# A change to a kernel

A Trainium2 kernel in raw Bass. Each change is traced through the code before it is run; then its result is given, and at the end why.

## The inputs

From the reference program:

~~~python
D_MODEL = 1024
BATCH = 1
SEQ = 512
DEPTH = 2
DEC_BATCH = 8
DEC_SEQ = 1
PAST_LEN = 4096
PAGE_SIZE = 128
N_MIX_LAYERS = (DEPTH + 1) // 2
N_CONV_LAYERS = DEPTH // 2
A_HEADS = 8
A_KV_HEADS = 2
A_GROUP = A_HEADS // A_KV_HEADS
A_HEAD_DIM = 64
WINDOW = 128
REL_BUCKETS = 32
REL_MAX_DIST = 128
B_HEADS = 4
B_DK = 64
B_DV = 128
B_CONV = 4
MLSTM_CHUNK = 64
FORGET_BIAS_LO = 3.0
FORGET_BIAS_HI = 6.0
C_WIDTH = D_MODEL
C_KERNEL = 31
N_GROUPS = 4
EXPERTS_PER_GROUP = 8
N_EXPERTS = N_GROUPS * EXPERTS_PER_GROUP
TOP_K = 2
EXPERT_FF = D_MODEL // 2
EXPERT_BLOCK = 128
EPS = 1e-6
A_Q = A_HEADS * A_HEAD_DIM
A_KV = A_KV_HEADS * A_HEAD_DIM
B_QK = B_HEADS * B_DK
B_V = B_HEADS * B_DV
MIX_WIDTH = A_Q + B_V
IN_COLS = A_Q + 2 * A_KV + 2 * B_QK + B_V + 2 * B_HEADS + B_V
SPLITS = (A_Q, A_Q + A_KV, A_Q + 2 * A_KV, A_Q + 2 * A_KV + 2 * B_QK,
          A_Q + 2 * A_KV + 2 * B_QK + B_V, A_Q + 2 * A_KV + 2 * B_QK + B_V + 2 * B_HEADS)
~~~

The reference program's inputs, by name, type and shape:

~~~text
x_prompt: float32 [1, 512, 1024]
x_sample: float32 [8, 1, 1024]
cache_win_k: float32 [1, 8, 128, 2, 64]
cache_win_v: float32 [1, 8, 128, 2, 64]
state_mlstm_c: float32 [1, 8, 4, 64, 128]
state_mlstm_n: float32 [1, 8, 4, 64]
state_mlstm_m: float32 [1, 8, 4]
state_mlstm_conv: float32 [1, 8, 3, 512]
state_conv: float32 [1, 8, 30, 1024]
norm_mix: float32 [2, 1024]
norm_ffn: float32 [2, 1024]
norm_final: float32 [1024]
rel_bias_table: float32 [32, 8]
w_in_mix: float32 [1, 1024, 2312]
b_mlstm_gates: float32 [1, 8]
w_mlstm_qk_conv: float32 [1, 4, 512]
attn_sinks: float32 [1, 8]
g_mlstm_norm: float32 [1, 512]
w_out_mix: float32 [1, 1024, 1024]
w_pw1: float32 [1, 1024, 2048]
b_pw1: float32 [1, 2048]
w_dw: float32 [1, 31, 1024]
b_dw: float32 [1, 1024]
ln_conv_g: float32 [1, 1024]
ln_conv_b: float32 [1, 1024]
w_pw2: float32 [1, 1024, 1024]
b_pw2: float32 [1, 1024]
w_router_group: float32 [2, 1024, 4]
b_router_group: float32 [2, 4]
w_router_expert: float32 [2, 4, 1024, 8]
b_router_expert: float32 [2, 4, 8]
w_expert_gate: float32 [2, 32, 1024, 512]
w_expert_up: float32 [2, 32, 1024, 512]
w_expert_down: float32 [2, 32, 512, 1024]
~~~

## The kernel

This version passes the check below. Parts that the changes do not touch are left out, as marked.

~~~python
import concourse.bass as bass
from concourse import mybir
from contextlib import ExitStack
import numpy as np
D = 1024
KT = D // 128
NP_, NS_ = 512, 8
TT = NP_ // 128
NT = TT + 1
TOK = NP_ + NS_
AH, AKV, HD, WIN = 8, 2, 64, 128
BH, DK, DV, CONV = 4, 64, 128, 4
VA = DV + 1
LCH = 128
CK = 31
NG, EG, NE, FF = 4, 8, 32, 512
# ... lines 17 to 61 left out
    c, at, out = constants(), 0, {}
# ... lines 63 to 66 left out
def build(nc, A, O):
# ... lines 68 to 70 left out
    AX = mybir.AxisListType.X
    ctx = ExitStack()
    with ctx:
# ... lines 74 to 100 left out
        X = sb("x", [128, NT, D])
# ... lines 102 to 105 left out
        P = ctx.enter_context(nc.psum_tensor("psum", [128, 8, 512], f32))
        SM = sb("small", [128, 256])
        def view(t, at, *dims):
            n = int(np.prod(dims))
# ... lines 110 to 118 left out
        ident, before, count_row, ones, part, samp = (const(n) for n in KEEP)
# ... lines 120 to 128 left out
        dve_seq, act_seq, pool_seq = sem("dve_seq"), sem("act_seq"), sem("pool_seq")
# ... lines 130 to 138 left out
        n_gain_in, n_squares, n_means, n_roots, n_h_ready, n_turned, n_copied = (
            sem(f"norm_{x}") for x in "gain_in squares means roots h_ready turned copied".split())
# ... lines 141 to 143 left out
        class Norm:
            def __init__(self, n, gain, HT, HN, G, JUNK, store, wait_x):
                self.n, self.gain, self.HT, self.HN, self.G, self.JUNK, self.store, self.wait_x = n, gain, HT, HN, G, JUNK, store, wait_x
# ... lines 147 to 151 left out
            def sp(self, sp):
                sp.dma_start(self.G, self.gain.rearrange("(a d) -> a d", a=1).to_broadcast((128, D))).then_inc(n_gain_in, 16)
# ... lines 154 to 168 left out
            def act_copies(self, act):
                for t in range(TT):
                    for j in range(2):
                        act.wait_ge(n_turned, self.at(2 * t + j + 1, HALVES))
                        nc.scalar.activation(self.HT[:, 4 * j:4 * j + 4, t * 128:(t + 1) * 128],
                                             P[:, (2 * t + j) % 4, :].rearrange("p (k n) -> p k n", k=4), ACT.Copy).then_inc(n_copied, 1)
                act.wait_ge(n_turned, self.at(HALVES, HALVES))
                nc.scalar.activation(self.HT[:, :, NP_:TOK], P[:, 0, 0:KT * NS_].rearrange("p (k n) -> p k n", k=KT), ACT.Copy).then_inc(n_copied, 1)
            def dve(self, dve, link):
# ... lines 178 to 183 left out
                for t in range(NT):
# ... lines 185 to 189 left out
                    nc.vector.scalar_tensor_tensor(out=self.HN[0:r, t % 2, :], in0=X[0:r, t, :], scalar=rr[0:r, t:t + 1],
                                                   in1=self.G[0:r, :], op0=ALU.mult, op1=ALU.mult).then_inc(n_h_ready, 1)
# ... lines 192 to 210 left out
        def carve(t, at, **parts):
            for n, dims in parts.items():
                M[n] = view(t, at, *dims)
                at += int(np.prod(dims))
# ... lines 215 to 235 left out
        names = """wqa_in wqk_in wva_in wg_in wv_in wog_in wo_in mc_in sink_in wc_in bg_in rel_in gmr_in cbuf_in rel_set line_made
# ... lines 237 to 242 left out
                   sm_ms sm_qn sog_made sog_scaled sm_ex2 sm_km sm_out wout wout_added""".split()
# ... lines 244 to 249 left out
        by_pool = "rel_in cbuf_in sink_in wc_in sinkc_in bg_in line_stored bias_in gmr_in m0_in cv_out c0_in sm_out".split()
# ... lines 251 to 559 left out
        def mixer_act(act):
# ... lines 561 to 565 left out
            cp = lambda o, i: nc.scalar.activation(o, i, ACT.Copy)
# ... lines 567 to 617 left out
            nc.scalar.activation(M["sg4"], M["qc"], ACT.Sigmoid).then_inc(E["conv_sig"], 1)
            for v in (M["sog"][:, 0:TT, :], M["sog"][0:NS_, TT, :]):
                last = nc.scalar.activation(v, v, ACT.Sigmoid)
# ... lines 621 to 630 left out
            link(nc.scalar.activation(M["ab"][0:BH, 0:NP_], M["ab"][0:BH, 0:NP_], ACT.Exp, scale=-1.0))
            nc.scalar.activation(M["ab"][0:BH, 0:NP_], M["ab"][0:BH, 0:NP_], ACT.Ln, bias=1.0).then_inc(E["lf_log"], 1)
            act.wait_ge(E["m_row"], 1)
            nc.scalar.activation(M["em"][0:BH, 0:NP_], M["cum"][0:BH, 0:NP_], ACT.Exp, scale=-1.0).then_inc(E["em_made"], 1)
            for c in range(TT):
                cs = slice(c * 128, (c + 1) * 128)
                last = nc.scalar.activation(M["ab"][0:BH, cs], M["mm"][0:BH, cs], ACT.Exp, scale=-1.0, bias=SM[0:BH, 40 + c:41 + c])
            last.then_inc(E["aw_made"], 1)
            for h in range(BH):
                act.wait_ge(E["dw_arg"], h + 1)
                nc.scalar.activation(M["dw"][:, h % 2, :], M["dw"][:, h % 2, :], ACT.Exp, scale=-1.0).then_inc(E["dw_exp"], 1)
# ... lines 642 to 648 left out
            link(nc.scalar.activation(SM[0:NS_, 68:72], SM[0:NS_, 68:72], ACT.Exp, scale=-1.0))
# ... lines 650 to 655 left out
        def mixer_dve(dve):
            link = Chain(dve, dve_seq)
# ... lines 658 to 697 left out
            def logits(i):
# ... lines 699 to 703 left out
                link(V.tensor_reduce(st[:, 0:2], L, AX, ALU.max))
# ... lines 705 to 742 left out
            link(V.tensor_reduce(mx, sc[0:AH], AX, ALU.max))
# ... lines 744 to 747 left out
            link(V.tensor_reduce(su, sc[0:AH], AX, ALU.add))
# ... lines 749 to 837 left out
            link(V.tensor_reduce(SM[:, 160:176], hs2, AX, ALU.add))
# ... lines 839 to 922 left out
        def carve_q(at, **parts):
            for n, dims in parts.items():
                Q[n] = view(AR, at, *dims)
                at += int(np.prod(dims))
# ... lines 927 to 964 left out
        class Pass:
# ... lines 966 to 1051 left out
            def copy_x(self, eng, e, before):
# ... lines 1053 to 1055 left out
                (nc.scalar.activation(dst, src, ACT.Copy) if bank else nc.vector.tensor_copy(dst, src)).then_inc(self.s[who], 1)
            def copy_y(self, eng, e, u, n, before):
# ... lines 1058 to 1062 left out
                (nc.scalar.activation(dst, src, ACT.Copy) if hf else nc.vector.tensor_copy(dst, src)).then_inc(self.s[who], 1)
            def sigmoid(self, act, e, u, before, first=False):
# ... lines 1065 to 1067 left out
                nc.scalar.activation(Q["sg"], P[:, 2, 0:FT * CAP], ACT.Sigmoid).then_inc(self.s["sig_made"], 1)
# ... lines 1069 to 1158 left out
        def moe_part(layer, final=False):
# ... lines 1160 to 1162 left out
            RE = {n: sem(n) for n in "logits g_arg g_exp w_arg w_exp picks ranks passes_made all_passed combined".split()}
# ... lines 1164 to 1166 left out
            if final:
                N4 = {n: sem("final_" + n) for n in "gain_in squares mean root made".split()}
# ... lines 1169 to 1246 left out
            def moe_dve(dve, layer):
                V = nc.vector
                link = Chain(dve, dve_seq)
                link.n = dve_links[0]
                moe_norm(layer).dve(dve, link)
                lg, m5, key, eq, oh1, oh2, rank = (Q[x] for x in "lg m5 key eq oh1 oh2 rank".split())
# ... lines 1253 to 1262 left out
                link(V.tensor_reduce(m5[:, 4, :], gl, AX, ALU.max))
                def pick(vals, top, n, out):
# ... lines 1265 to 1267 left out
                    link(V.tensor_reduce(m5[:, 9, :], k, AX, ALU.max))
# ... lines 1269 to 1273 left out
                split = lambda v: v.rearrange("p t (g e) -> p t g e", g=NG)
# ... lines 1275 to 1279 left out
                link(V.tensor_reduce(m5[:, 5, :], em, AX, ALU.max))
                pick(em, m5[:, 5, :], NE, oh1)
                link(V.scalar_tensor_tensor(out=em, in0=oh1, scalar=-BIG, in1=em, op0=ALU.mult, op1=ALU.add))
                link(V.tensor_reduce(m5[:, 6, :], em, AX, ALU.max))
                V.tensor_tensor(m5[:, 7, :], m5[:, 6, :], m5[:, 5, :], ALU.subtract).then_inc(RE["w_arg"], 1)
                pick(em, m5[:, 6, :], NE, oh2)
                link(V.tensor_scalar(oh1[:, TT, :], oh1[:, TT, :], samp, None, ALU.mult))
                link(V.tensor_scalar(oh2[:, TT, :], oh2[:, TT, :], samp, None, ALU.mult))
                V.tensor_tensor(key, oh1, oh2, ALU.add).then_inc(RE["picks"], 1)
                V.tensor_copy(VAL[:, :, :, 0], part.unsqueeze(2).to_broadcast((128, NT, NE)))
                for t in range(NT):
                    V.memset(VAL[:, t, :, 1], 128.0 * t)
                V.memset(VAL[:, :, :, 2], 1.0)
                V.tensor_scalar(VAL[:, :, :, 3], oh2, float(TOK), None, ALU.mult)
                dve.wait_ge(RE["ranks"], 1)
                dve.wait_ge(RE["picks"], 1)
                p5 = P[:, 5, 0:NT * NE].rearrange("p (t e) -> p t e", t=NT)
                link(V.scalar_tensor_tensor(out=rank, in0=p5, scalar=1.0, in1=key, op0=ALU.add, op1=ALU.mult))
                link(V.tensor_scalar(rank, rank, -1.0, None, ALU.add))
                link(V.tensor_reduce(m5[:, 10, 0:1], P[:, 5, NT * NE:(NT + 1) * NE], AX, ALU.max))
                link(V.tensor_scalar(key[:, 0, 0:PASSES - 1], count_row[:, 0:PASSES - 1], float(CAP), float(CAP), ALU.mult, ALU.add))
                link(V.tensor_scalar(key[:, 0, 0:PASSES - 1], key[:, 0, 0:PASSES - 1], m5[:, 10, 0:1], None, ALU.is_lt))
                link(V.tensor_reduce(m5[:, 10, 1:2], key[:, 0, 0:PASSES - 1], AX, ALU.add))
                V.tensor_copy(CNT[:, 0:1], m5[:, 10, 1:2]).then_inc(RE["passes_made"], 1)
                for t in (NT - 2, NT - 1):
                    dve.wait_ge(n_stored[t % 2], moe_norm(layer).at_store(t))
                main_pass.slots(dve, link, 0)
                dve.wait_ge(RE["g_exp"], 1)
                dve.wait_ge(RE["w_exp"], 1)
                link(V.tensor_reduce(m5[:, 8, :], ge, AX, ALU.add))
                link(V.reciprocal(m5[:, 8, :], m5[:, 8, :]))
                link(V.tensor_scalar(m5[:, 9, :], m5[:, 7, :], 1.0, None, ALU.add))
                link(V.reciprocal(m5[:, 9, :], m5[:, 9, :]))
                link(V.tensor_tensor(m5[:, 8, :], m5[:, 8, :], m5[:, 9, :], ALU.mult))
                link(V.tensor_tensor(m5[:, 9, :], m5[:, 8, :], m5[:, 7, :], ALU.mult))
                main_pass.middle(dve, 0, main_pass.hidden)
                def again(b):
                    dve.wait_ge(main_pass.s["pass_done"], 1)
                    dve.wait_ge(more_pass.s["pass_done"], b + 1)
                    V.tensor_scalar(rank, rank, -float(CAP), None, ALU.add).then_inc(more_pass.s["fallen"], 1)
                    dve.wait_ge(more_pass.s["fallen"], more_pass.at("fallen", 1, b))
                    more_pass.slots(dve, MoreLink(dve, b), b)
                    more_pass.middle(dve, b, more_pass.hidden)
                more(dve, layer, again)
                for t in range(NT):
                    r = rows(t)
                    for k in range(2):
                        n_on = t // 3 + 1
                        dve.wait_ge(y_in[3 * k + t % 3], 16 * n_on)
                        ins = V.scalar_tensor_tensor(out=X[0:r, t, :], in0=(Q["yb"] if k else Q["xg"])[0:r, t % 3, :], scalar=m5[0:r, 8 + k, t:t + 1], in1=X[0:r, t, :],
                                                     op0=ALU.mult, op1=ALU.add)
                        if k == 0:
                            link(ins)
                    ins.then_inc(RE["combined"], 1)
                if final:
                    dve.wait_ge(N4["squares"], 1)
                    V.tensor_scalar(fms, fss, 1.0 / D, EPS, ALU.mult, ALU.add).then_inc(N4["mean"], 1)
                    dve.wait_ge(N4["root"], 1)
                    link(V.reciprocal(frr, frt))
                    dve.wait_ge(N4["gain_in"], 16)
                    for t in range(NT):
                        r = rows(t)
                        V.scalar_tensor_tensor(out=X[0:r, t, :], in0=X[0:r, t, :], scalar=frr[0:r, t:t + 1], in1=G_[0:r, :], op0=ALU.mult, op1=ALU.mult).then_inc(N4["made"], 1)
                dve_links[0] = link.n
            class MoreLink:
                def __init__(self, eng, b):
                    self.eng, self.b, self.n = eng, b, 0
                def __call__(self, ins):
                    self.n += 1
                    ins.then_inc(more_pass.s["step"], 1)
                    self.eng.wait_ge(more_pass.s["step"], more_pass.at("step", self.n, self.b))
            with nc.Block() as block:
                @block.sync
                def _(sp):
                    moe_sp(sp, layer)
                @block.gpsimd
                def _(pool):
                    moe_pool(pool, layer)
                @block.scalar
                def _(act):
                    moe_act(act, layer)
                @block.tensor
                def _(pe):
                    moe_pe(pe, layer)
                @block.vector
                def _(dve):
# ... lines 1366 to 1372 stand in the diff
            for n, dims in parts.items():
                C[n] = view(t, at, *dims)
                at += int(np.prod(dims))
            return at
        NV = CK + 5
        W1 = view(R, 0, KT, 2 * D)
        W2 = view(R, KT * 2 * D, KT, D)
        endc = carve_c(R, KT * 3 * D, y=(CT, TOK), diag=(CT, TAPS_PE, 128), strows=(2, D), prod=(NS_, CT, ROW0))
# ... lines 1381 to 1386 stand in the diff
        C["stat"] = C["prod"].rearrange("p a b c -> p (a b c)")[:, 0:4 * 128].rearrange("p (b a n) -> p b a n", b=2, a=2)
        endc = carve_c(AR, 0, ht=(KT, TOK), ext=(CT, ROW0 + NP_), gain=(D,), vec=(CT, NV), us=(CT, NS_), ys=(CT, NS_))
        assert endc <= 10240, endc
        C["hn"] = C["ext"].rearrange("p a b -> p (a b)")[:, 0:2 * D].rearrange("p (a d) -> p a d", a=2)
        C["b2"] = C["gain"]
        C["pout"] = C["ht"].rearrange("p a b -> p (a b)")[:, 0:D]
        C["sout"] = C["ht"].rearrange("p a b -> p (a b)")[:, D:2 * D]
        C["gs"] = C["sig"][:, 0, 0:CT * NS_].rearrange("p (c b) -> p c b", c=CT)
        def conv_part():
# ... lines 1396 to 1402 stand in the diff
            tap = lambda c, j: vec[:, c, j:j + 1]
            bdw, lng, lnb, ba, bg = (vec[:, :, CK + i] for i in range(5))
            HALF = D // 2
            st_conv = A["state_conv"][0]
            def cols(t):
                return slice(t * 128, t * 128 + rows(t))
            with nc.Block() as block:
                @block.gpsimd
                def _(pool):
                    G = nc.gpsimd
                    out_dma(pool, O["s_conv"][0, :, 0:CK - 2, :], st_conv[:, 1:CK - 1, :])
                    pool.wait_ge(n_turned, 3 * HALVES)
                    G.memset(C["ext"][:, :, 0:ROW0], 0.0).then_inc(F["pad_set"], 1)
                    pool.wait_ge(F["vec_copied"], 1)
                    for c in range(CT):
                        G.tensor_tensor(C["diag"][:, c], ident.unsqueeze(1).to_broadcast((128, TAPS_PE, 128)),
                                        vec[:, c, CK - TAPS_PE:CK].unsqueeze(2).to_broadcast((128, TAPS_PE, 128)), ALU.mult).then_inc(F["diag_made"], 1)
                    pool.wait_ge(n_h_ready, 3 * NT)
                    pool.wait_ge(F["b2_in"], 16)
# ... lines 1422 to 1427 stand in the diff
                    pool.wait_ge(out_pool, stores["pool"])
                @block.sync
                def _(sp):
                    norm.sp(sp)
                    V_ = C["vrows"]
                    sp.dma_start(V_[0:CK, :], A["w_dw"][0]).then_inc(F["vec_in"], 16)
                    for i, n in enumerate(("b_dw", "ln_conv_g", "ln_conv_b")):
                        sp.dma_start(V_[CK + i:CK + i + 1, :], A[n]).then_inc(F["vec_in"], 16)
                    sp.dma_start(V_[CK + 3:CK + 5, :], A["b_pw1"][0].rearrange("(a d) -> a d", a=2)).then_inc(F["vec_in"], 16)
                    for hf, n in enumerate(("w1a_in", "w1b_in")):
                        for g in range(2):
                            cs = slice(g * D + hf * HALF, g * D + (hf + 1) * HALF)
                            sp.dma_start(W1[:, :, cs], w1[:, :, cs]).then_inc(F[n], 16)
                        if hf == 0:
                            for j in range(2):
                                sp.dma_start(C["strows"][0:4 * ROW0, j, :], st_conv[4 * j:4 * j + 4].rearrange("b k c -> (b k) c")).then_inc(F["st_in"], 16)
                    sp.dma_start(W2, A["w_pw2"][0].rearrange("(k p) n -> p k n", p=128)).then_inc(F["w2_in"], 16)
                    sp.wait_ge(n_h_ready, 3 * NT)
                    sp.dma_start(C["b2"], A["b_pw2"].to_broadcast((128, D))).then_inc(F["b2_in"], 16)
                    sp.wait_ge(F["glu_done"], CT)
                    load_weights(sp, 1, 0, 0, weight_in, lambda i: None)
                    load_weights(sp, 1, 1, 1, weight_in, lambda i: None, (0,))
                    sp.wait_ge(F["biased"], NT)
                    sp.wait_ge(F["pw_done"], 2 * NT)
                    load_router(sp, 1)
                @block.tensor
                def _(pe):
                    norm.pe(pe)
                    pe.wait_ge(F["vec_in"], 16 * 5)
                    for c in range(CT):
                        last = nc.tensor.transpose(P[:, 4, c * NV:(c + 1) * NV], C["vrows"][0:NV, c * 128:(c + 1) * 128], ident[0:NV, 0:NV])
                    last.then_inc(F["vec_turned"], 1)
                    HT = C["ht"]
                    pe.wait_ge(n_copied, 3 * HALVES)
                    pe.wait_ge(F["vec_copied"], 1)
                    def glu(c):
                        if c % 4 == 0:
                            pe.wait_ge(F["w1b_in" if c else "w1a_in"], 32)
                        if c >= 2:
                            pe.wait_ge(F["u_made"], c - 1)
                        for g in range(2):
                            for k in range(KT):
                                w = W1[:, k, g * D + c * 128:g * D + (c + 1) * 128]
                                nc.tensor.matmul(P[:, 4, g * 64 + c * NS_:g * 64 + (c + 1) * NS_], w, HT[:, k, NP_:TOK], start=(k == 0), stop=(k == KT - 1))
                            for k in range(KT):
                                w = W1[:, k, g * D + c * 128:g * D + (c + 1) * 128]
                                last = nc.tensor.matmul(P[:, 2 * (c % 2) + g, :], w, HT[:, k, 0:NP_], start=(k == 0), stop=(k == KT - 1))
                        last.then_inc(F["glu_done"], 1)
                    def taps(c):
                        pe.wait_ge(F["u_made"], c + 1)
                        pe.wait_ge(F["diag_made"], c + 1)
                        if c == 0:
                            pe.wait_ge(F["st_used"], CT // 2)
                            pe.wait_ge(F["pad_set"], 1)
                        if c >= 2:
                            pe.wait_ge(F["taps_used"], c - 1)
                        for j in range(TAPS_PE):
                            at = CK - TAPS_PE + j
                            last = nc.tensor.matmul(P[:, 5 + c % 2, :], C["diag"][:, c, j, :], C["ext"][:, c, at:at + NP_], start=(j == 0), stop=(j == TAPS_PE - 1))
                        last.then_inc(F["taps_done"], 1)
                    glu(0)
                    pe.wait_ge(F["st_in"], 32)
                    for i in range(CT // 2):
                        if i == 3:
                            pe.wait_ge(F["st_used"], 1)
                        for c in (2 * i, 2 * i + 1):
                            for j in range(2):
                                last = nc.tensor.transpose(P[:, 5 + i % 3, (2 * (c % 2) + j) * 120:(2 * (c % 2) + j + 1) * 120],
                                                           C["strows"][0:120, j, c * 128:(c + 1) * 128], ident[0:120, 0:120])
                        last.then_inc(F["st_turned"], 1)
                    glu(1)
                    for p in range(1, CT // 2):
                        glu(2 * p)
                        glu(2 * p + 1)
                        taps(2 * p - 2)
                        taps(2 * p - 1)
                    taps(CT - 2)
                    taps(CT - 1)
                    pe.wait_ge(F["us_made"], 1)
                    pe.wait_ge(F["u_made"], CT)
                    for c in range(CT):
                        nc.tensor.transpose(P[0:ROW0, c // 4, (c % 4) * 128:(c % 4 + 1) * 128], C["ext"][:, c, NP_:NP_ + ROW0], ident)
                        last = nc.tensor.transpose(P[0:NS_, 2 + c // 4, (c % 4) * 128:(c % 4 + 1) * 128], C["us"][:, c, :], ident)
                    last.then_inc(F["out_turned"], 1)
# ... lines 1512 to 1518 stand in the diff
                            pe.wait_ge(F["centred"], t - 1)
                        for k in range(CT):
                            last = nc.tensor.matmul(P[:, t % 2, 0:rows(t)], ones, C["y"][:, k, cols(t)], start=(k == 0), stop=(k == CT - 1))
                        last.then_inc(F["mean_done"], 1)
                    def variance(t):
                        pe.wait_ge(F["squared"], t + 1)
                        if t >= 2:
                            pe.wait_ge(F["var_made"], t - 1)
                        for k in range(CT):
                            last = nc.tensor.matmul(P[:, 2 + t % 2, 0:rows(t)], ones, C["sq"][:, t % 2, k, 0:rows(t)], start=(k == 0), stop=(k == CT - 1))
                        last.then_inc(F["var_done"], 1)
                    def project(t):
                        r = rows(t)
                        pe.wait_ge(F["z_made"], t + 1)
                        for hf in range(2):
                            g = 2 * t + hf
                            if g == 0:
                                pe.wait_ge(F["w2_in"], 16)
                                pe.wait_ge(F["taps_used"], CT)
                            if g >= 4:
                                pe.wait_ge(F["pw_added"], g - 3)
                            for k in range(CT):
                                last = nc.tensor.matmul(P[0:r, 4 + g % 4, :], C["y"][:, k, cols(t)], W2[:, k, hf * 512:(hf + 1) * 512], start=(k == 0), stop=(k == CT - 1))
                            last.then_inc(F["pw_done"], 1)
                    mean(0)
                    mean(1)
                    variance(0)
                    for t in range(NT):
                        if t + 2 < NT:
                            mean(t + 2)
                        if t + 1 < NT:
                            variance(t + 1)
                        project(t)
                @block.scalar
                def _(act):
                    link = Chain(act, act_seq)
                    link.n = act_links[0]
                    norm.act(act, link)
# ... lines 1557 to 1569 stand in the diff
                        last = nc.scalar.activation(C["sout"][0:NS_, j * 512:(j + 1) * 512], P[0:NS_, 2 + j, :], ACT.Copy)
                    last.then_inc(F["out_copied"], 1)
                    for t in range(NT):
                        act.wait_ge(F["centred"], t + 1)
                        if t >= 2:
                            act.wait_ge(F["var_done"], t - 1)
                        nc.scalar.activation(C["sq"][:, t % 2, :, 0:rows(t)], C["y"][:, :, cols(t)], ACT.Square).then_inc(F["squared"], 1)
                        act.wait_ge(F["var_made"], t + 1)
                        st = C["stat"][:, t % 2, 1, 0:rows(t)]
                        nc.scalar.activation(st, st, ACT.Sqrt).then_inc(F["rooted"], 1)
                        act.wait_ge(F["arg_made"], t + 1)
                        if t >= 2:
                            act.wait_ge(F["z_made"], t - 1)
                        nc.scalar.activation(C["sw"][:, t % 2, :, 0:rows(t)], C["y"][:, :, cols(t)], ACT.Sigmoid).then_inc(F["swish_sig"], 1)
                    act_links[0] = link.n
                @block.vector
                def _(dve):
                    V = nc.vector
                    link = Chain(dve, dve_seq)
                    link.n = dve_links[0]
                    norm.dve(dve, link)
                    dve.wait_ge(F["vec_turned"], 1)
                    V.tensor_copy(vec, P[:, 4, 0:CT * NV].rearrange("p (c v) -> p c v", c=CT)).then_inc(F["vec_copied"], 1)
                    dve.wait_ge(F["vec_copied"], 1)
                    for i in range(CT // 2):
                        dve.wait_ge(F["st_turned"], i + 1)
                        for c in (2 * i, 2 * i + 1):
                            src = P[:, 5 + i % 3, (c % 2) * 240:(c % 2) * 240 + 240].rearrange("p (b k) -> p b k", b=NS_)
                            last = V.tensor_tensor(C["prod"][:, :, c, :], src, vec[:, c, 0:ROW0].unsqueeze(1).to_broadcast((128, NS_, ROW0)), ALU.mult)
# ... lines 1599 to 1614 stand in the diff
                                    ins = V.tensor_scalar(y, src, tap(x, 0), bdw[:, x:x + 1], ALU.mult, ALU.add)
                                else:
                                    ins = V.scalar_tensor_tensor(out=y, in0=src, scalar=tap(x, j), in1=y, op0=ALU.mult, op1=ALU.add)
                                link.n += 1
# ... lines 1619 to 1628 stand in the diff
                    pair_taps(0)
# ... lines 1630 to 1636 stand in the diff
                            bc = lambda v: v.unsqueeze(2).to_broadcast((128, CT, NS_))
                            dve.wait_ge(F["u_made"], CT)
                            p4 = P[:, 4, 0:128].rearrange("p (g c b) -> p g c b", g=2, c=CT)
                            V.tensor_tensor(us, p4[:, 0], bc(ba), ALU.add)
                            V.tensor_tensor(gs, p4[:, 1], bc(bg), ALU.add).then_inc(F["us_arg"], 1)
                            dve.wait_ge(F["us_sig"], 1)
                            V.tensor_tensor(us, us, gs, ALU.mult).then_inc(F["us_made"], 1)
                            dve.wait_ge(F["us_made"], 1)
                            link(V.tensor_tensor(gs, us, bc(vec[:, :, CK - 1]), ALU.mult))
                            link(V.tensor_tensor(ys, ys, gs, ALU.add))
# ... lines 1647 to 1653 stand in the diff
                        dve.wait_ge(F["mean_done"], t + 1)
                        link(V.tensor_scalar(st[:, 0, 0:r], P[:, t % 2, 0:r], 1.0 / D, None, ALU.mult))
                        V.tensor_tensor(y, y, st[:, 0, 0:r].unsqueeze(1).to_broadcast((128, CT, r)), ALU.subtract).then_inc(F["centred"], 1)
                    def scale(t):
                        r, st = rows(t), C["stat"][:, t % 2]
                        y = C["y"][:, :, cols(t)]
                        dve.wait_ge(F["var_done"], t + 1)
                        V.tensor_scalar(st[:, 1, 0:r], P[:, 2 + t % 2, 0:r], 1.0 / D, EPS, ALU.mult, ALU.add).then_inc(F["var_made"], 1)
                        dve.wait_ge(F["rooted"], t + 1)
                        link(V.reciprocal(st[:, 1, 0:r], st[:, 1, 0:r]))
                        link(V.tensor_tensor(y, y, st[:, 1, 0:r].unsqueeze(1).to_broadcast((128, CT, r)), ALU.mult))
                        wide = lambda v: v.unsqueeze(2).to_broadcast((128, CT, r))
                        link(V.tensor_tensor(y, y, wide(lng), ALU.mult))
                        V.tensor_tensor(y, y, wide(lnb), ALU.add).then_inc(F["arg_made"], 1)
                    def swish(t):
                        y = C["y"][:, :, cols(t)]
                        dve.wait_ge(F["swish_sig"], t + 1)
                        V.tensor_tensor(y, y, C["sw"][:, t % 2, :, 0:rows(t)], ALU.mult).then_inc(F["z_made"], 1)
                    def residual(g):
                        t, hf, r = g // 2, g % 2, rows(g // 2)
                        if hf == 0:
                            dve.wait_ge(F["biased"], t + 1)
                        dve.wait_ge(F["pw_done"], g + 1)
                        x = X[0:r, t, hf * 512:(hf + 1) * 512]
                        V.tensor_tensor(x, x, P[0:r, 4 + g % 4, :], ALU.add).then_inc(F["pw_added"], 1)
                    centre(0)
                    for t in range(NT):
                        if t + 1 < NT:
                            centre(t + 1)
                        scale(t)
                        swish(t)
                        if t >= 1:
                            residual(2 * t - 2)
                            residual(2 * t - 1)
                    residual(2 * TT)
                    residual(2 * TT + 1)
                    dve_links[0] = link.n
            part_ends()
        with nc.Block() as block:
            @block.gpsimd
            def _(pool):
                mixer_pool(pool)
            @block.sync
            def _(sp):
                mixer_sp(sp)
                sp.wait_ge(E["wout"], 2 * NT)
                sp.wait_ge(E["sm_out"], 64)
                sp.wait_ge(out_pool, stores["pool"])
                load_router(sp, 0)
                load_weights(sp, 0, 0, 0, weight_in, lambda i: None)
            @block.scalar
            def _(act):
                act_links[0] = mixer_act(act)
            @block.tensor
            def _(pe):
                mixer_pe(pe)
            @block.vector
            def _(dve):
                dve_links[0] = mixer_dve(dve)
        part_ends()
        moe_part(0)
        conv_part()
        moe_part(1, final=True)
INS = ["x_prompt", "x_sample", "cache_win_k", "cache_win_v", "state_mlstm_c", "state_mlstm_n", "state_mlstm_m",
       "state_mlstm_conv", "state_conv", "norm_mix", "norm_ffn", "norm_final", "rel_bias_table", "w_in_mix",
       "b_mlstm_gates", "w_mlstm_qk_conv", "attn_sinks", "g_mlstm_norm", "w_out_mix", "w_pw1", "b_pw1", "w_dw", "b_dw",
       "ln_conv_g", "ln_conv_b", "w_pw2", "b_pw2", "w_router_group", "b_router_group", "w_router_expert",
       "b_router_expert", "w_expert_gate", "w_expert_up", "w_expert_down"]
OUTS = [("y_prompt", (1, NP_, D)), ("y_sample", (NS_, 1, D)),
        ("p_win_k", (1, 1, WIN, AKV, HD)), ("p_win_v", (1, 1, WIN, AKV, HD)), ("p_mlstm_c", (1, 1, BH, DK, DV)),
        ("p_mlstm_n", (1, 1, BH, DK)), ("p_mlstm_m", (1, 1, BH)), ("p_mlstm_conv", (1, 1, CONV - 1, 512)), ("p_conv", (1, 1, CK - 1, D)),
        ("s_win_k", (1, NS_, WIN, AKV, HD)), ("s_win_v", (1, NS_, WIN, AKV, HD)), ("s_mlstm_c", (1, NS_, BH, DK, DV)),
        ("s_mlstm_n", (1, NS_, BH, DK)), ("s_mlstm_m", (1, NS_, BH)), ("s_mlstm_conv", (1, NS_, CONV - 1, 512)),
        ("s_conv", (1, NS_, CK - 1, D))]
def kernel(**inputs):
    import concourse.bacc as bacc
    from concourse.bass_utils import run_bass_kernel_spmd
    nc = bacc.Bacc("TRN2", target_bir_lowering=False, num_devices=1)
    arrays, A, O = {}, {}, {}
    for name in INS:
# ... lines 1734 to 1746 left out
~~~

## The check

Each version is built for the chip and then run in the instruction-level simulator with its race detector on. The run must end, and the outputs must be finite and agree with the reference within bounds. A version can fail by a data race, a semaphore race, a deadlock, NaN or inf, wrong values, a read of memory that it has not written, or a refusal by the build. The simulator fills memory that was never written with NaN and refuses most reads of bytes that still belong to an earlier tile. The race detector takes semaphore waits and drains, with what follows from them, as order. Queue order serves between TensorE's matmuls and transposes, except in the row-tile case below; on another engine it does not order a compute instruction's write after an earlier compute instruction's read, whatever the distance. It also counts as data races, when nothing orders them, two engines on one PSUM bank and 32-partition quadrant, reads included; two matmuls from different row tiles of one tiling mode into one bank and quadrant; and two Pool instructions in which different Q7 cores both read or both write the same 16 partitions, the cores being counted from each operand's start partition. A wait on an engine's compute instruction covers its earlier compute instructions. Most reads of SBUF or PSUM bytes last written under another tensor's name are refused, padding included.

## Change 1, to the kernel above

~~~diff
--- before.py
+++ after.py
@@ -1366,7 +1366,8 @@
                     moe_dve(dve, layer)
             part_ends()
         CT = D // 128
-        TAPS_PE = 4
+        TAPS_PE, TAPS_POOL = 4, 7
+        TAPS_DVE = CK - TAPS_PE - TAPS_POOL
         ROW0 = CK - 1
         C = {}
         def carve_c(t, at, **parts):
@@ -1381,6 +1382,8 @@
         assert endc <= 3 * EXP, (endc, 3 * EXP)
         C["vrows"] = C["y"].rearrange("p a b -> p (a b)")[:, 0:D]
         C["sig"] = C["strows"]
+        C["term"] = C["prod"].rearrange("p a b c -> p (a b c)")[:, 0:3 * NP_].rearrange("p (a n) -> p a n", a=3)
+        C["acc"] = C["strows"][:, :, NP_:2 * NP_]
         flat = C["diag"].rearrange("p a b c -> p (a b c)")
         C["sq"] = flat[:, 0:2 * D].rearrange("p (b k n) -> p b k n", b=2, k=CT)
         C["sw"] = flat[:, 2 * D:4 * D].rearrange("p (b k n) -> p b k n", b=2, k=CT)
@@ -1396,7 +1399,7 @@
             part_begins()
             F = {n: sem("cv_" + n) for n in """vec_in st_in w1a_in w1b_in w2_in b2_in vec_turned vec_copied st_turned st_used pad_set
                  diag_made glu_done sig_made u_made us_arg us_sig us_made taps_done taps_used out_turned out_copied
-                 mean_done centred squared var_done var_made rooted arg_made swish_sig z_made pw_done pw_added biased ys_made""".split()}
+                 mean_done centred squared var_done var_made rooted arg_made swish_sig z_made pw_done pw_added biased ys_made ys_summed term_made term_used acc_used""".split()}
             norm = Norm(2, A["norm_mix"][1], C["ht"], C["hn"], C["gain"], AR[:, 0:D], False, lambda e, t: None)
             w1 = A["w_pw1"][0].rearrange("(k p) n -> p k n", p=128)
             vec = C["vec"]
@@ -1422,6 +1425,17 @@
                     for t in range(NT):
                         r = rows(t)
                         G.tensor_tensor(X[0:r, t, :], X[0:r, t, :], C["b2"][0:r, :], ALU.add).then_inc(F["biased"], 1)
+                    for c in range(CT):
+                        if c >= 2:
+                            pool.wait_ge(F["acc_used"], c - 1)
+                        acc = C["acc"][:, c % 2, :]
+                        for j in range(1, TAPS_POOL):
+                            m = c * TAPS_POOL + j
+                            pool.wait_ge(F["term_made"], m + 1)
+                            if j > 1:
+                                pool.wait_ge(F["term_used"], m)
+                            old = C["term"][:, (m - 1) % 3, :] if j == 1 else acc
+                            G.tensor_tensor(acc, old, C["term"][:, m % 3, :], ALU.add).then_inc(F["term_used"], 2 if j == 1 else 1)
                     pool.wait_ge(F["out_copied"], 1)
                     out_dma(pool, O["p_conv"][0, 0], C["pout"][0:ROW0, :])
                     out_dma(pool, O["s_conv"][0, :, CK - 2, :], C["sout"][0:NS_, :])
@@ -1512,7 +1526,7 @@
                     def mean(t):
                         if t == 0:
                             pe.wait_ge(F["out_copied"], 1)
-                            pe.wait_ge(F["taps_used"], CT)
+                            pe.wait_ge(F["acc_used"], CT)
                         if t == TT:
                             pe.wait_ge(F["ys_made"], 1)
                         if t >= 2:
@@ -1557,13 +1571,29 @@
                     norm.act_copies(act)
                     act.wait_ge(F["vec_copied"], 1)
                     act.wait_ge(F["st_turned"], CT // 2)
+                    def products(c):
+                        for j in range(TAPS_POOL):
+                            m = c * TAPS_POOL + j
+                            if j == 0:
+                                act.wait_ge(F["u_made"], c + 1)
+                            if m >= 3:
+                                act.wait_ge(F["term_used"], m - 2)
+                            at = TAPS_DVE + j
+                            nc.scalar.activation(C["term"][:, m % 3, :], C["ext"][:, c, at:at + NP_], ACT.Copy, scale=tap(c, at)).then_inc(F["term_made"], 1)
                     for c in range(CT):
                         act.wait_ge(F["glu_done"], c + 1)
                         if c >= 2:
                             act.wait_ge(F["u_made"], c - 1)
                         nc.scalar.activation(C["sig"][:, c % 2, 0:NP_], P[:, 2 * (c % 2) + 1, :], ACT.Sigmoid, bias=vec[:, c, CK + 4:CK + 5]).then_inc(F["sig_made"], 1)
-                    act.wait_ge(F["us_arg"], 1)
-                    nc.scalar.activation(C["gs"], C["gs"], ACT.Sigmoid).then_inc(F["us_sig"], 1)
+                        if c == 1:
+                            act.wait_ge(F["pad_set"], 1)
+                            act.wait_ge(F["ys_summed"], 1)
+                        if c == CT - 1:
+                            act.wait_ge(F["us_arg"], 1)
+                            nc.scalar.activation(C["gs"], C["gs"], ACT.Sigmoid).then_inc(F["us_sig"], 1)
+                        if c:
+                            products(c - 1)
+                    products(CT - 1)
                     act.wait_ge(F["out_turned"], 1)
                     for j in range(2):
                         nc.scalar.activation(C["pout"][0:ROW0, j * 512:(j + 1) * 512], P[0:ROW0, j, :], ACT.Copy)
@@ -1599,16 +1629,30 @@
                         last.then_inc(F["st_used"], 1)
                     dve.wait_ge(F["st_used"], CT // 2)
                     ys = C["ys"]
-                    link(V.tensor_reduce(ys.rearrange("p c b -> p b c"), C["prod"], AX, ALU.add))
+                    V.tensor_reduce(ys.rearrange("p c b -> p b c"), C["prod"], AX, ALU.add).then_inc(F["ys_summed"], 1)
+                    dve.wait_ge(F["ys_summed"], 1)
                     def glu(c):
                         if c == 0:
                             dve.wait_ge(n_turned, 3 * HALVES)
                         dve.wait_ge(F["sig_made"], c + 1)
                         V.scalar_tensor_tensor(out=C["ext"][:, c, ROW0:ROW0 + NP_], in0=P[:, 2 * (c % 2), :], scalar=vec[:, c, CK + 3:CK + 4], in1=C["sig"][:, c % 2, 0:NP_],
                                                op0=ALU.add, op1=ALU.mult).then_inc(F["u_made"], 1)
+                    def add_taps(c):
+                        for x in (c, c + 1):
+                            dve.wait_ge(F["taps_done"], x + 1)
+                            y = C["y"][:, x, 0:NP_]
+                            V.tensor_tensor(y, y, P[:, 5 + x % 2, :], ALU.add).then_inc(F["taps_used"], 1)
+                        for x in (c, c + 1):
+                            y = C["y"][:, x, 0:NP_]
+                            dve.wait_ge(F["taps_used"], x + 1)
+                            dve.wait_ge(F["term_used"], (x + 1) * TAPS_POOL)
+                            V.tensor_tensor(y, y, C["acc"][:, x % 2, :], ALU.add).then_inc(F["acc_used"], 1)
                     def pair_taps(c):
                         dve.wait_ge(F["u_made"], c + 2)
-                        for j in range(CK - TAPS_PE):
+                        for j in range(TAPS_DVE):
+                            if c and j == 10:
+                                dve.wait_ge(dve_seq, link.n)
+                                add_taps(c - 2)
                             for x in (c, c + 1):
                                 y, src = C["y"][:, x, 0:NP_], C["ext"][:, x, j:j + NP_]
                                 if j == 0:
@@ -1619,10 +1663,6 @@
                                 ins.then_inc(dve_seq, 1)
                                 dve.wait_ge(dve_seq, link.n - 1)
                         dve.wait_ge(dve_seq, link.n)
-                    def add_taps(c):
-                        for x in (c, c + 1):
-                            dve.wait_ge(F["taps_done"], x + 1)
-                            V.tensor_tensor(C["y"][:, x, 0:NP_], C["y"][:, x, 0:NP_], P[:, 5 + x % 2, :], ALU.add).then_inc(F["taps_used"], 1)
                     glu(0)
                     glu(1)
                     dve.wait_ge(F["pad_set"], 1)
@@ -1630,7 +1670,6 @@
                     for p in range(1, CT // 2):
                         glu(2 * p)
                         glu(2 * p + 1)
-                        add_taps(2 * p - 2)
                         if p == CT // 2 - 1:
                             dve.wait_ge(F["glu_done"], CT)
                             us, gs = C["us"], C["gs"]
@@ -1647,7 +1686,7 @@
                             V.tensor_tensor(C["y"][:, :, NP_:TOK], ys, bc(bdw), ALU.add).then_inc(F["ys_made"], 1)
                         pair_taps(2 * p)
                     add_taps(CT - 2)
-                    dve.wait_ge(F["taps_used"], CT)
+                    dve.wait_ge(F["acc_used"], CT)
                     def centre(t):
                         r, st = rows(t), C["stat"][:, t % 2]
                         y = C["y"][:, :, cols(t)]
~~~

### Trace

1. The diff in order.
- Constants: TAPS_POOL=7, TAPS_DVE=31-4-7=20.
- Views: `term` is three 512-float slots over `prod`. `acc` is columns 512..1023 of both rows of `strows`; `sig` uses columns 0..511.
- Semaphores: ys_summed, term_made, term_used, acc_used.
- Pool: six adds per channel into `acc[c%2]`.
- PE: `mean(0)` waits acc_used 8 in place of taps_used 8.
- ACT: `products(c)`, seven scaled copies per channel, interleaved with the sigmoids; the `gs` sigmoid moves to c==7.
- DVE: the reduce signals ys_summed; `add_taps` also adds `acc`, and moves to j==10 of the next pair; taps 0..19 only; the final wait is acc_used 8.

2. Tap coverage. DVE takes j=0..19. ACT takes `at = TAPS_DVE + j`, 20..26. PE takes `CK - TAPS_PE + j`, 27..30. All 31 taps occur once. The widest new read is ext[:, c, 26:538], within 542. `tap(c, at)` is a [128,1] operand of `vec`, and ACT waits vec_copied. The Trainium skill gives ACTIVATE a per-partition pointer scale, so `ACT.Copy` with `scale=` has a legal operand form.

3. Sizes. `prod` holds 8·8·30=1920 floats and `term` needs 1536. `strows` is (2,1024), and `acc` takes its upper half. No carve grows. GpSimd reads and writes only SBUF here, never PSUM.

4. Does `term` overwrite `prod` while DVE reduces it? ACT waits `F["ys_summed"], 1` at c==1, before `products(0)`. The reduce itself raises that semaphore. DVE also waits for it, replacing the removed `link`, so later reads of `ys` are ordered. Closed.

5. Does `acc` overwrite state rows that PE still transposes? Pool's first add waits term_made 2. ACT issued those products after ys_summed, and ACT also waited st_turned 4. Every transpose from `strows` is therefore finished. `gs` is sig[:,0,0:64], disjoint from `acc`. Closed.

6. Does ACT read initialised `ext`? `products(0)` waits u_made 1 and follows pad_set 1. `products(c)` waits u_made c+1 at j=0. The pad memset covers columns 0..29 and glu writes 30..541. Nothing in the printed part rewrites `ext` afterwards.

7. Ring counts on `term`. For c=0, m=0,1,2 are written without a term_used wait. Pool at j=1 waits term_made 2, adds slots 0 and 1, and raises term_used to 2. At j=2 it waits term_made 3 and term_used 2, reads slot 2, and raises it to 3. ACT at m=3 waits term_used 1, overwriting slot 0, whose reader supplied the 2. At m=6 it waits 4, so the add of m=3 is done. j=6 ends at 7.

8. Channel change, c=1. m=7 goes to slot 1, and its wait for 5 covers the read of m=4. m=8 goes to slot 2 and waits 6, covering m=5. m=9 goes to slot 0 and waits 7, covering m=6. Pool's j=1 needs m=7 and m=8 only, so it does not depend on m=9: no ring lock. It raises term_used to 9; m=10 waits 8 and gets it. For the last channel, m=55 waits 53 and the final value is 56. Can Pool's j=1 of channel 1 start before j=6 of channel 0 finishes? Yes, but it writes the other `acc` row and reads slots 1 and 2 while j=6 reads slot 0. Each core works through its share in order, so completion counts stay ordered.

9. Pool dependencies. The in-place add at j>1 waits `term_used, m`, which is reached only when the previous add completed: m=2 needs 2, m=9 needs 9. All operands start at partition 0, so each core stays on its own 16 partitions. Channel 2 reuses row 0 after acc_used 1, raised by DVE's read of channel 0. Channel 7 waits 6, the read of channel 5. Closed.

10. Is an increment of 2 legal? The Trainium skill's overview says compute semaphores increment by 1, which leaves a doubt about whether that is a hard limit; the code of `then_inc` is not printed. Arithmetically the count is consistent, and term_used has one incrementing engine in one order. This stays a small build risk.

11. Deadlock, first trips. ACT runs sig0, sig1, products(0), sig2, products(1), sig3, products(2), sig4, products(3). Pool can finish channels 0 and 1 without acc_used. Its preceding wait for b2_in depends on SP, which waits only for n_h_ready in front of that load. So sig2 and sig3 are reached; DVE runs pair_taps(0), glu(2), glu(3), then pair_taps(2). At j==10 `add_taps(0)` waits taps_done 2, given by PE after glu(3), which needs u_made 2, and term_used 14, already reachable. acc_used becomes 2 and releases Pool channels 2 and 3.

12. Middle trip. DVE's glu(5) needs sig5, behind products(3), whose Pool work needs acc_used 2: present. PE's taps(2), taps(3) need taps_used 1 and 2: present. pair_taps(4) calls `add_taps(2)`, needing taps_done 4 and term_used 28: reachable. acc_used becomes 4. ACT then runs products(4), sig6, products(5), sig7; Pool channel 5 needs acc_used 4: present.

13. Last trip. DVE waits us_sig before pair_taps(6). ACT gives the `gs` sigmoid right after sig7, before products(6), so it does not stand behind Pool channel 6, which needs acc_used 5. `add_taps(4)` needs taps_done 6 and term_used 42, both independent of products(6). It raises acc_used to 6, releasing channels 6 and 7. The final `add_taps(6)` needs 8 and 56. ACT's out copies follow products(7), and Pool's out_copied wait follows its loop. No cycle.

14. DVE ordering in `add_taps`. The preceding `dve.wait_ge(dve_seq, link.n)` drains the tap chain, and pair_taps(c-2) ended with the same wait. The first loop adds PSUM for x=c and c+1; the second waits taps_used x+1 before touching that y again. On return, j=10 of the new pair reads its own y, whose writes are complete.

15. PSUM. DVE reads banks 5 and 6; PE rewrites each after taps_used c-1. Banks 0..3 at the output transposes follow u_made 8. `mean(0)` waits out_copied and acc_used 8, covering the ACT reads and the last y writes. `project` keeps taps_used 8.

16. Later aliases. `stat` covers part of `term`; DVE writes it after term_used 56, so Pool's readers are done, and ACT's writes before them. `sq` and `sw` cover `diag`; ACT writes them after `centred`, which follows DVE's taps_done waits. DVE writes `gs` after u_made 8, covering its own earlier reads of `sig`. Closed.

17. Weighing. No race, cycle or miscount is found; summation order changes only fp32 rounding. The riskiest access is ACT overwriting a `term` slot, closed by `act.wait_ge(F["term_used"], m - 2)` together with the increment of 2 at j==1. Remaining doubts are the builder's view of that increment and the semaphore total, whose allocation is left out. The forecast is a pass.

Verdict before the run: it passes the check (chance of passing: 87 in 100).

### Result

The version passed the check.

## Why change 1 passed

A near version deadlocked:

~~~text
DeadlockException: Deadlock detected!
simulate(): machine quiescent with 37 timeline(s) still parked — deadlock:
  core 0 I-5886: parked on SemWait { wait: SyncWait { sync_type: semaphore, id: 158, ant_name: Some("cv_acc_used"), wait_mode: sem_ge_imm, wait_value: Some(5), wait_reg: None }, receive_overhead_ns: 8 }
  core 0 I-5949: parked on SemWait { wait: SyncWait { sync_type: semaphore, id: 165, ant_name: Some("cv_pw_done"), wait_mode: sem_ge_imm, wait_value: Some(10), wait_reg: None }, receive_overhead_ns: 0 }
[cut]
~~~

From that version to this one:

~~~diff
--- before.py
+++ after.py
@@ -1589,9 +1589,10 @@
                             act.wait_ge(F["pad_set"], 1)
                             act.wait_ge(F["ys_summed"], 1)
+                        if c == CT - 1:
+                            act.wait_ge(F["us_arg"], 1)
+                            nc.scalar.activation(C["gs"], C["gs"], ACT.Sigmoid).then_inc(F["us_sig"], 1)
                         if c:
                             products(c - 1)
                     products(CT - 1)
-                    act.wait_ge(F["us_arg"], 1)
-                    nc.scalar.activation(C["gs"], C["gs"], ACT.Sigmoid).then_inc(F["us_sig"], 1)
                     act.wait_ge(F["out_turned"], 1)
                     for j in range(2):
~~~

The tightest place is one circle through ACT, DVE and Pool at the last pair. DVE executes `dve.wait_ge(F["us_sig"], 1)` before `pair_taps(6)`. Only inside that call, at j==10, does `add_taps(4)` raise acc_used from 4 to 6. Pool's channel 6 waits `F["acc_used"], c - 1`, which is 5. In `products(6)`, m=42, 43 and 44 need term_used 40, 41 and 42, all reached when channel 5 ends at 42. m=45 needs 43, which only Pool's channel 6 can give.

This version puts the `gs` sigmoid under `if c == CT - 1:`, after sig7 and before `products(6)`. At that point products(5) is behind ACT and needs only acc_used 4, so us_sig arrives and DVE goes on.

The near version issued the sigmoid after `products(CT - 1)`. ACT then stopped at m=45, DVE at us_sig and Pool at acc_used. The message shows `cv_acc_used` parked with `wait_value: Some(5)`, which is Pool's wait at c=6. The wait for `cv_pw_done` 10 matches SP's `2 * NT` and is a consequence. The ACT and DVE parks are cut from the message and follow from the code. The deciding rule comes from the code: each engine's stream meets its waits in order, and a wait cannot be met by work queued behind it.

The trace in hindsight. The forecast was right. Step 13 decided it: it names DVE's us_sig wait before pair_taps(6), the sigmoid's place "right after sig7, before products(6)", and channel 6's need for acc_used 5, the value in the near run's message.

The ring counts of steps 7 and 8 recount: channel 0 ends at 7, channel 1's first add gives 9, and the last channel ends at 56.

Step 10 was an open door, since `then_inc` is not printed. The Trainium skill's overview gives compute semaphores an increment of 1, yet the build and the simulator accepted 2; on the chip it is not run. Step 17's doubt about the semaphore total rested on left-out lines, and the build's acceptance settles it.

To carry over. When work moved to another engine adds a buffer handshake in the middle of an existing chain, walk each engine's stream at the last trip. Check that no signal a consumer needs is issued behind work that waits for that consumer's later release.
